# A change to a kernel

A Trainium2 kernel in raw Bass. Each change is traced through the code before it is run; then its result is given, and at the end why.

## The inputs

From the reference program:

~~~python
D_MODEL = 1024
BATCH = 1
SEQ = 512
DEPTH = 2
MEM_LEN = 256
EPS = 1e-6
POS_OFFSET_MAX = 1024
N_GROUPS_MIX = 4
GROUP_W = 256
D_MIX = N_GROUPS_MIX * GROUP_W
MLA_HEADS = 4
MLA_Q_RANK = 256
MLA_KV_RANK = 128
MLA_NOPE = 64
MLA_ROPE = 32
MLA_QK_DIM = MLA_NOPE + MLA_ROPE
MLA_V = GROUP_W // MLA_HEADS
ROPE_THETA = 10000.0
Q_BLOCK = 128
POOL_WINDOWS = (2, 4, 8, 16)
POOL_GROUP = GROUP_W // len(POOL_WINDOWS)
SWA_HEADS = 4
SWA_KV_HEADS = 2
SWA_HEAD_DIM = GROUP_W // SWA_HEADS
SWA_WINDOW = 128
CONV_W = 3
CONV_CH = GROUP_W
A_COLS = MLA_Q_RANK + MLA_KV_RANK + MLA_ROPE
B_COLS = GROUP_W
C_COLS = (SWA_HEADS + 2 * SWA_KV_HEADS) * SWA_HEAD_DIM
D_COLS = 3 * CONV_CH
IN_COLS = A_COLS + B_COLS + C_COLS + D_COLS
XA_HEADS = 4
XA_HEAD_DIM = 64
N_EXPERT_GROUPS = 4
EXPERTS_PER_GROUP = 8
N_EXPERTS = N_EXPERT_GROUPS * EXPERTS_PER_GROUP
TOP_K = 2
D_EXPERT = 256
MOE_BLOCK = 256
kernel_name = "hybrid_parallel_heads_mla_pool_swa_conv_hmoe"
~~~

The reference program's inputs, by name, type and shape:

~~~text
x: float32 [1, 512, 1024]
mem: float32 [1, 256, 1024]
positions: int32 [1, 512]
norm_mix: float32 [2, 1024]
w_in: float32 [2, 1024, 1952]
mla_g_cq: float32 [2, 256]
mla_w_uq: float32 [2, 256, 384]
mla_g_ckv: float32 [2, 128]
mla_w_ukv: float32 [2, 128, 512]
mla_g_q: float32 [2, 96]
mla_g_k: float32 [2, 96]
pool_w: float32 [2, 4, 64, 64]
pool_scale: float32 [2, 256]
swa_g_q: float32 [2, 64]
swa_g_k: float32 [2, 64]
swa_sinks: float32 [2, 4]
conv_w: float32 [2, 3, 256]
conv_b: float32 [2, 256]
mix_out_norm: float32 [2, 1024]
w_mix_out: float32 [2, 1024, 1024]
norm_xa: float32 [2, 1024]
norm_mem: float32 [2, 1024]
xa_w_q: float32 [2, 1024, 256]
xa_w_kv: float32 [2, 1024, 512]
xa_g_q: float32 [2, 64]
xa_g_k: float32 [2, 64]
xa_w_o: float32 [2, 256, 1024]
norm_ffn: float32 [2, 1024]
w_group: float32 [2, 1024, 4]
b_group: float32 [2, 4]
w_expert: float32 [2, 1024, 32]
b_expert: float32 [2, 32]
w_gate: float32 [2, 32, 1024, 256]
w_up: float32 [2, 32, 1024, 256]
w_down: float32 [2, 32, 256, 1024]
~~~

## The kernel

This version passes the check below. Parts that the changes do not touch are left out, as marked.

~~~python
from contextlib import ExitStack
from itertools import cycle
import concourse.bass as bass
from concourse import mybir
import math
import numpy as np
ALU = mybir.AluOpType
ACT = mybir.ActivationFunctionType
F32 = mybir.dt.float32
F32R = mybir.dt.float32r
BF16 = mybir.dt.bfloat16
I32 = mybir.dt.int32
U32 = mybir.dt.uint32
AX_X = mybir.AxisListType.X
P = 128
SEQ = 512
D = 1024
DEPTH = 2
KD = D // P
NT = SEQ // P
# ... lines 21 to 23 left out
GW = 256
HD = 64
QK = 96
ROPE = 32
# ... lines 28 to 35 left out
NG = 4
MIX_ORDER = (0, 1, 3, 2)
NE = 32
EPG = NE // NG
FF = 256
SLOTS = 64
PAIRS = NE // 2
OVF = 16
SORTED = 2 * SEQ + SLOTS
HALVES = 2
NEG = -1e30
BIG = 1e30
HALF = P // 2
# ... lines 49 to 80 left out
        for half in range(2):
# ... lines 82 to 103 left out
    shape = (DEPTH, PAIRS, 2, P, 2, KD // 2, FF)
# ... lines 105 to 113 left out
        self.job = {}
        self.order = []
    def use(self, name, bank, frees=1):
        self.full[bank] += 1
        self.job[name] = (bank, self.full[bank], self.free[bank])
        self.free[bank] += frees
        self.order.append(name)
# ... lines 121 to 128 left out
    kind, _, pair, _ = unit
# ... lines 130 to 146 left out
def dense_plan(units):
# ... lines 148 to 183 left out
    def mix(t, *items):
        for k in items:
            b.use(("mix", t, *MIX_ITEMS[k]), next(ring))
# ... lines 187 to 286 left out
    route(2)
# ... lines 288 to 298 stand in the diff
    for b in (head, step, tail):
        back = b is not head
        b.use(("gu",), 4, frees=2)
        if not back:
            for k in range(2):
# ... lines 304 to 319 stand in the diff
    xa_kv_ready=2 * NM, x_ssq=2, x_rstd=2, xn_ready=NT, hT_ready=2 * NT, hT1_ready=2 * NT, hT2_ready=2 * NT,
# ... lines 321 to 327 stand in the diff
    xhi_ready=NT, xlo_ready=NT, x_final=NT, M_ready=1, exp_arg=1, exp_done=1, route_ready=1, layer_done=1,
)
MOE_COUNTS = dict(gu_half=1, xw_ready=1, Wt_ready=1, silu_ready=1, hh_ready=1, hhT_ready=1, yhi_ready=2, ylo_ready=2)
def build(nc, a, out):
    units = attention_units()
    dense = dense_plan(units)
    head, step, tail = moe_plans()
    ctx = ExitStack()
    with ctx:
# ... lines 337 to 339 left out
        E_BYTES = 3 * 8192
        wgu = [at(f"wgu{s}", [P, 2, 2, KD // 2, 2, FF], F32, 2 * s * E_BYTES) for s in range(2)]
        wdn = [at(f"wdn{s}", [P, 2, 2, D], F32, 2 * s * E_BYTES + 32768) for s in range(2)]
# ... lines 343 to 351 left out
        sqC_ = at("sqC_", [P, 2, SEQ], F32, E_BYTES)
        sqP = at("sqP", [P, 2, SEQ], F32, E_BYTES + 10240)
        windowed = [at("windowed0", [P, SEQ], F32, E_BYTES + 14336), at("windowed1", [P, SEQ], F32, E_BYTES + 4096)]
        sqS = at("sqS", [P, 2, SEQ], F32, E_BYTES + 16384)
        sqM = at("sqM", [P, 2, SEQ], F32, E_BYTES + 20480)
# ... lines 357 to 380 left out
        X = at("X", [P, NT, D], F32, o)
# ... lines 382 to 397 left out
        sqA = at("sqA", [P, 3, SEQ], F32, o + 6144)
# ... lines 399 to 405 left out
        rt = at("rt", [P, 16, NT * NE], F32, o + 8192)
# ... lines 407 to 413 left out
        yhi = at("yhi", [P, 2, D], F32R, late)
        diag = at("diag", [P, 2 * NT, P], F32, late + 4096)
        ranked = at("ranked", [P, 2 * NT, P], F32, late + 12288)
        ylo = at("ylo", [P, 2, D], F32R, late + 8192)
# ... lines 418 to 421 left out
        comb = at("comb", [P, 4, 512], F32, late + 4096)
# ... lines 423 to 428 left out
        Wt = at("Wt", [P, 2, SEQ], F32R, late)
# ... lines 430 to 433 left out
        hhT = at("hhT", [P, 2, P], F32, late + 6144)
        late += 7168
        assert late == o - 8192
        def small(name, shape, dt=F32):
            nonlocal o
            n = int(np.prod(shape[1:])) * (2 if dt == BF16 else 4)
            got = at(name, shape, dt, o)
            o += -(-n // 32) * 32
            return got
# ... lines 443 to 447 left out
        ones16 = small("ones16", [P, P], BF16)
        iota = small("iota", [P, SEQ])
        ones = small("ones", [P, 2])
# ... lines 451 to 473 left out
        stat = small("stat", [P, 32])
        rsq_h = small("rsq_h", [P, 32])
        rsq_t = small("rsq_t", [P, 32])
# ... lines 477 to 483 stand in the diff
        rC = small("rC", [P, NT, 8])
        ssqA = small("ssqA", [P, NT, 8])
# ... lines 486 to 492 stand in the diff
        sink_e = small("sink_e", [P, 2, 4])
# ... lines 494 to 499 left out
        slot_0 = small("slot_0", [P, 1])
        slot = small("slot", [P, 1])
        ws = small("ws", [P, PAIRS])
        wsq = small("wsq", [P, 1])
        M16 = small("M16", [P, NT, NE], BF16)
# ... lines 505 to 507 left out
        ps = ctx.enter_context(nc.psum_tensor("ps", [P, 8, 512], F32))
        S = {n: ctx.enter_context(nc.semaphore(n)) for n in (*LAYER_COUNTS, *MOE_COUNTS)}
# ... lines 510 to 516 left out
        sem = lambda n: ctx.enter_context(nc.semaphore(n))
# ... lines 518 to 523 left out
        comb_kept, comb_added = map(sem, ("comb_kept", "comb_added"))
# ... lines 525 to 527 left out
        def done(l, name, n):
            return l * LAYER_COUNTS[name] + n
        def mdone(l, p, name, n):
            return (l * PAIRS + p) * MOE_COUNTS[name] + n
        def mjob(l, p, name):
            first = isinstance(p, int) and p == 0
# ... lines 534 to 560 left out
        def freed(name):
            return bank_free[dense.job[name][0]]
        def mfreed(name):
            return moe_free[(step if name in step.job else head if name in head.job else tail).job[name][0]]
        def wait_apart(eng, semaphore, value):
            eng.wait_ge(semaphore, value)
            eng.sem_inc(waited, 1)
# ... lines 568 to 591 left out
        def _(sp):
# ... lines 593 to 619 left out
            for l in range(DEPTH):
# ... lines 621 to 665 left out
                with sp.If(n_ovf > 0):
                    multiplied(l, PAIRS - 2, ("down", 1))
                    with sp.Fori(0, n_ovf) as q:
# ... lines 669 to 671 left out
                        row, j = l * PAIRS + e // 2, e % 2
                        for half in range(2):
                            sp.dma_start(wgu[0][:, half, 0].rearrange("p c u n -> p (c u n)"),
                                         expert_rows(wgu_d[half], row, j)).then_inc(ovf_w, 16)
                        sp.dma_start(wdn[0][:, 0].rearrange("p c n -> p (c n)"),
                                     expert_rows(wd_d, row, j)).then_inc(ovf_w, 16)
                    wait_apart(sp, ovf_pe, (before + n_ovf) * OVF_PE)
                multiplied(l, PAIRS - 2, ("down", 1))
# ... lines 680 to 690 stand in the diff
        def _(pool):
# ... lines 692 to 715 left out
            combined, scaled = nc.gpsimd.tensor_tensor, nc.gpsimd.tensor_scalar
            def row(i):
                return rt[:, i, 0:NE]
            table, low = rt[:, 2, 0:4 * OVF], rt[:, 2, 4 * OVF:5 * OVF]
            expert, first, second, split = (table[:, k * OVF:(k + 1) * OVF] for k in range(4))
# ... lines 721 to 769 left out
            for l in range(DEPTH):
# ... lines 771 to 790 stand in the diff
        @block.scalar
        def _(act):
            def copy(dst, src, scale=1.0):
                return nc.scalar.activation(dst, src, ACT.Copy, scale=scale)
# ... lines 795 to 815 left out
            def exponentials(l, unit, u, pr):
                kind, t, _, nk = unit
# ... lines 818 to 847 left out
            for l in range(DEPTH):
# ... lines 849 to 1062 left out
                for t in range(NT):
                    copy(xhi[:, t], X[:, t], scale=rstd_x[:, t:t + 1]).then_inc(S["xhi_ready"], 1)
                act.wait_ge(S["exp_arg"], done(l, "exp_arg", 1))
                nc.scalar.activation(rt[:, 10, 0:NT * NG], rt[:, 10, 0:NT * NG], ACT.Exp)
                nc.scalar.activation(rt[:, 11, 0:NT], rt[:, 11, 0:NT], ACT.Exp)
# ... lines 1068 to 1075 stand in the diff
                    return act.value_load(spans[0:1, bass.ds(e, 1)], min_val=0, max_val=2 * SEQ)
                def from_first(j, s0):
                    copy(xw[:, :, j, 0:SLOTS], xgT[:, :, bass.ds(s0, SLOTS)])
# ... lines 1079 to 1085 left out
                def first_windows(chunks, signal):
# ... lines 1087 to 1090 left out
                    act.nop().then_inc(S[signal], 1)
                def windows_second(p):
                    act.drain()
                    for j in range(2):
# ... lines 1095 to 1103 stand in the diff
                        wait_apart(act, S["G_used"], done(l, "G_used", 2))
                        for j in range(2):
                            from_first(j, first_spans[j])
                    for c in range(0, KD, 2):
                        bank = mfull(act, l, 0, ("sorted", half, c))
                        copy(xgT[:, c, half * SEQ:(half + 1) * SEQ], bank, scale=gains[:, 2, c:c + 1]
                             ).then_inc(mfreed(("sorted", half, c)), 1)
# ... lines 1111 to 1115 left out
                def step_(p, parity, ahead):
# ... lines 1117 to 1136 left out
                    for h in range(2):
                        bank, n, _ = mjob(l, p, ("down", h))
# ... lines 1139 to 1177 left out
        def _(dve):
# ... lines 1179 to 1182 left out
            def mean_eps(dst, src, n):
                ts(dst, src, 1.0 / n, EPS, ALU.mult, ALU.add)
# ... lines 1185 to 1231 left out
            def normalised(l, unit, u, pr):
                kind, _, _, nk = unit
# ... lines 1234 to 1249 left out
            def turned(l, unit, u, pt):
                if turned_banks(unit) == 2:
                    bank = full(dve, l, ("T", unit, 1))
                    w = turned_width(unit)
                    nc.vector.tensor_copy(pt[:, u % 2, 512:512 + w], bank[:, 0:w]).then_inc(freed(("T", unit, 1)), 1)
            def output_gained(l, unit):
                kind, t = unit[:2]
                c = {"mla": 4, "swa": 6}[kind]
                bank = emptied(dve, l, ("O", kind, t))
                tt(yT[:, c:c + 2, t * P:(t + 1) * P], bank[:, 0:2 * P].rearrange("p (c m) -> p c m", c=2),
# ... lines 1260 to 1271 stand in the diff
                    g, h = MIX_ITEMS[k]
                    bank = full(dve, l, ("mix", t, g, h))
                    xh = X[:, t, h * 512:(h + 1) * 512]
                    stt(xh, bank, rstdY[:, g, t:t + 1], xh, ALU.mult, ALU.add).then_inc(freed(("mix", t, g, h)), 1)
# ... lines 1276 to 1285 left out
            def is_first(out_, code, n, op):
                shape = [P, NT, n]
# ... lines 1288 to 1299 left out
            for w in range(4):
                rows = slice((w % 2) * HALF, (w % 2 + 1) * HALF)
                nc.vector.memset(inv_w[rows, w // 2:w // 2 + 1], 1.0 / WINDOWS[w])
                nc.vector.memset(inv_n[rows, w // 2, :], float(WINDOWS[w]))
            def positions_turned():
# ... lines 1305 to 1332 left out
                for c in range(2):
                    stt(inv_n[:, c], iota[:, 0:16], 1.0, inv_n[:, c], ALU.add, ALU.min)
# ... lines 1335 to 1340 stand in the diff
                dve.wait_ge(gains_in, (l + 1) * 16)
                for i in range(l, NM):
                    for h in range(2):
                        bank = full(dve, l, ("memT", i, h))
                        g = gains[:, 3, 4 * h:4 * h + 4].unsqueeze(2).to_broadcast([P, 4, P])
                        tt(hmT[:, 4 * h:4 * h + 4, i * P:(i + 1) * P], bank.rearrange("p (c m) -> p c m", c=4), g,
                           ALU.mult).then_inc(freed(("memT", i, h)), 1)
# ... lines 1348 to 1498 left out
                def pool_out(m):
                    bank = emptied(dve, l, ("pool", m))
                    ts(yT[:, m], bank, pool_s[:, 2 + m:3 + m], None, ALU.mult).then_inc(freed(("pool", m)), 1)
                    signal("yP_ready")
                def key_transposed(t):
                    bank = full(dve, l, ("kAT", t))
                    ts(kTA[0:QK, :, t * P:(t + 1) * P], bank[0:QK].rearrange("p (h m) -> p h m", h=4),
                       g_qk[0:QK, 1:2], None, ALU.mult).then_inc(freed(("kAT", t)), 1)
                    signal("kAT_ready")
                def sums_taken(job):
# ... lines 1509 to 1522 stand in the diff
                        pooled(0)
# ... lines 1524 to 1641 left out
                def r32(i):
                    return rt[:, i].rearrange("p (t e) -> p t e", t=NT)
# ... lines 1644 to 1671 left out
                shape = [P, 2, NT, NE]
# ... lines 1673 to 1681 left out
                def row(i):
                    return rt[:, i, 0:NE]
# ... lines 1684 to 1693 left out
                by_half = "p (g t e) -> p g t e"
                ranked_from = bank[:, 0:NT * NE].rearrange(by_half, g=HALVES, e=NE)
                counted = bank[:, NT * NE:]
                n_lists = HALVES * NE
                nc.vector.tensor_tensor_scan(rt[:, 4, 1:n_lists], counted[:, 0:n_lists - 1],
                                             rt[:, 2, NT:NT + n_lists - 1], 0.0, ALU.add, ALU.add)
                dve.drain()
                lists = rt[:, 4, 0:n_lists].rearrange("p (g e) -> p g e", g=HALVES)
# ... lines 1702 to 1708 stand in the diff
                    stt(xlo[:, t], X[:, t], rstd_x[:, t:t + 1], xhi[:, t].bitcast(F32), ALU.mult, ALU.subtract)
                    signal("xlo_ready")
                def one_hot(t):
# ... lines 1712 to 1717 left out
                    stt(hot, iota[:], place[:, 1, t:t + 1], hot.bitcast(F32), ALU.is_equal, ALU.add)
# ... lines 1719 to 1730 stand in the diff
                        ts(xgT[:, c, half * SEQ:(half + 1) * SEQ], bank, gains[:, 2, c:c + 1], None,
                           ALU.mult).then_inc(mfreed(("sorted", half, c)), 1)
# ... lines 1733 to 1770 left out
                def placed():
                    shape = [P, 2 * NT, P]
                    tt(diag[:], ident[:].unsqueeze(1).to_broadcast(shape),
                       flat(srel).unsqueeze(2).to_broadcast(shape), ALU.mult)
                    nc.vector.memset(all_ones, 1.0)
# ... lines 1776 to 1792 stand in the diff
                    dve.drain()
                    stt(Wt[:, parity], places[:, 1], slot[:], W1[:], ALU.is_equal, ALU.add)
                    dve.drain()
                    ts(slot[:], slot[:], float(P), None, ALU.add)
                    signal("Wt_ready")
# ... lines 1798 to 1814 stand in the diff
                        slot_weights()
                        dve.wait_ge(S["places_ready"], done(l, "places_ready", 2))
                        spread(parity)
                    for h in range(2):
                        dve.wait_ge(S["yhi_ready"], mdone(l, p, "yhi_ready", h + 1))
                        bank = ps[:, step.job["down", h][0], :]
                        c = slice(h * 512, (h + 1) * 512)
                        stt(ylo[:, parity, c], bank, ws[:, bass.ds(p, 1)], yhi[:, parity, c].bitcast(F32),
                            ALU.mult, ALU.subtract).then_inc(mfreed(("down", h)), 1)
# ... lines 1824 to 1826 left out
                one_hot(1)
# ... lines 1828 to 1840 stand in the diff
                placed()
                chosen(rank_k, rank)
# ... lines 1843 to 1850 left out
                step_(PAIRS - 1, 1, True)
# ... lines 1852 to 1860 stand in the diff
                    ts(srel[:], srel[:], -float(NE * SLOTS), None, ALU.add)
                    with dve.Fori(0, n_ovf) as q:
# ... lines 1863 to 1897 left out
                        for part in range(2):
                            dve.wait_ge(ovf_pe, tile * OVF_PE + 5 + part)
                            for n in range(4 * part, 4 * part + 4):
                                xh = X[:, n // 2, (n % 2) * 512:(n % 2 + 1) * 512]
# ... lines 1902 to 1905 left out
        def _(pe):
# ... lines 1907 to 1913 left out
            def filled(name):
                return bank_full[dense.job[name][0]]
            def mbank_of(l, p, name):
                bank, _, before = mjob(l, p, name)
                pe.wait_ge(moe_free[bank], before + 1)
                return ps[:, bank, :]
            def mfilled(name):
                return moe_full[(step if name in step.job else head if name in head.job else tail).job[name][0]]
# ... lines 1922 to 2025 left out
            def sums(bank, n, sq, tiles):
                for t in tiles:
                    last = mm(bank[:, n:n + 1], sq[:, t * P:(t + 1) * P], ones[:, 0:1], start=True, stop=True)
                    n += 1
                return last
            pe.wait_ge(ident_ready, 1)
            for l in range(DEPTH):
# ... lines 2033 to 2065 left out
                for i in range(NM):
# ... lines 2067 to 2070 left out
                    last.then_inc(filled(("kxT", i)), 1)
# ... lines 2072 to 2074 left out
                for t in range(NT):
                    pe.wait_ge(S["qC_ready"], done(l, "qC_ready", t + 1))
                    bank = bank_of(l, ("cT", t))
                    for c in range(3):
# ... lines 2079 to 2090 stand in the diff
                channels(l, ("B", 0), ring1, 0, (("stA",), latent_sums))
                def heads(t):
# ... lines 2093 to 2095 left out
                    mm(bank[:, 0:384], cqT[:, 1, q], w_uq[:, 1, :], start=False, stop=True
                       ).then_inc(filled(("qA", t)), 1)
                    bank = bank_of(l, ("kvA", t))
                    mm(bank, cqT[:, 2, q], w_ukv[:], start=True, stop=True).then_inc(filled(("kvA", t)), 1)
# ... lines 2100 to 2114 left out
                def between(n):
# ... lines 2116 to 2141 left out
                    if n == 7:
                        channels(l, ("D", 4), ring0, P)
                        pe.wait_ge(S["sqS_joined"], done(l, "sqS_joined", 1))
                        bank = bank_of(l, ("stY", 0))
                        sums(bank, 8, sqS[:, 0], range(NT))
                    if n == 8:
                        pe.wait_ge(S["sqP_joined"], done(l, "sqP_joined", 1))
                        pooled_bank = ps[:, dense.job["stY", 0][0], :]
                        def pooled_sums(_, c):
                            if c < NT:
                                last = sums(pooled_bank, c, sqP[:, 0], [c])
# ... lines 2153 to 2176 stand in the diff
                        mix(0, 4, 5, 6, 7)
                def mix(t, *items):
                    for k in items:
                        g, h = MIX_ITEMS[k]
                        if k == 0:
                            pe.wait_ge(S["yO_ready"], done(l, "yO_ready", NT))
                        if k == 3:
                            pe.wait_ge(S["yO_ready"], done(l, "yO_ready", NT + t + 1))
                        bank = bank_of(l, ("mix", t, g, h))
                        w = (ring1, ring0)[h]
                        for j in range(2):
                            c = 2 * g + j
                            last = mm(bank, yT[:, c, t * P:(t + 1) * P], w[:, c, 0:512], start=j == 0, stop=j == 1)
                        last.then_inc(filled(("mix", t, g, h)), 1)
# ... lines 2191 to 2223 left out
                def project(t, h):
# ... lines 2225 to 2230 left out
                    last.then_inc(filled(("wo", t, h)), 1)
                def route(t):
                    pe.wait_ge(S["hT2_ready"], done(l, "hT2_ready", 2 * t + 2))
                    bank = bank_of(l, ("route", t))
                    for c in range(KD):
                        last = mm(bank[:, 0:36], hT[:, c, t * P:(t + 1) * P], w_rt[:, c, :],
# ... lines 2237 to 2247 stand in the diff
                mix(1, 2, 3, 4, 5, 6, 7)
                query(0)
# ... lines 2250 to 2296 left out
                per = NT // HALVES
                for t in range(NT):
                    first = t // per * per
                    for j in range(first, t + 1):
                        mm(bank[:, t * NE:(t + 1) * NE], (earlier16 if j == t else ones16)[:], M16[:, j, :],
# ... lines 2302 to 2309 stand in the diff
                    half, inner = t // per, t % per
                    wait_apart(pe, S["xhi_ready"], done(l, "xhi_ready", t + 1))
# ... lines 2312 to 2317 left out
                    for c in range(KD):
# ... lines 2319 to 2321 left out
                        last = mm(bank, xlo[:, t, c::KD], hot, start=False, stop=inner == per - 1)
                        if inner == per - 1:
# ... lines 2324 to 2336 stand in the diff
                    pe.wait_ge(S["place_ready"], done(l, "place_ready", 1))
                    for k in range(2):
                        bank = mbank_of(l, 0, ("places", k))
                        mm(bank, all_ones, diag[:, NT * k:NT * (k + 1), :], start=True, stop=True
                           ).then_inc(mfilled(("places", k)), 1)
# ... lines 2342 to 2348 left out
                def step_(p, parity, back):
                    first = isinstance(p, int) and p == 0
# ... lines 2351 to 2355 left out
                    for c in range(KD):
                        if first and c == KD // 2:
                            pe.wait_ge(S["xw_ready"], mdone(l, 0, "xw_ready", 1))
                        if c % (KD // 2) == 0:
                            pe.wait_ge(gu_in[parity][2 * c // KD], uses_before(l, p, parity) * 16 + 16)
                        for j in range(2):
                            r = slice(j * SLOTS, (j + 1) * SLOTS)
                            last = mm(bank[r], xw[:, c, j, 0:SLOTS], wgu[parity][:, 2 * c // KD, j, c % (KD // 2)],
# ... lines 2364 to 2374 stand in the diff
                    bank = mbank_of(l, p, ("hhT",))
                    for c in range(2):
# ... lines 2377 to 2383 stand in the diff
                    pe.wait_ge(S["hhT_ready"], mdone(l, p, "hhT_ready", 1))
# ... lines 2385 to 2394 stand in the diff
                    step_(2 * i + 1, 1, True)
# ... lines 2396 to 2399 left out
                before = pe.value_load(ovf[0:1, 1:2], min_val=0, max_val=DEPTH * OVF)
# ... lines 2401 to 2407 stand in the diff
                        wait_apart(pe, ovf_dve, tile * OVF_DVE + 1)
# ... lines 2409 to 2461 left out
~~~

## The check

Each version is built for the chip and then run in the instruction-level simulator with its race detector on. The run must end, and the outputs must be finite and agree with the reference within bounds. A version can fail by a data race, a semaphore race, a deadlock, NaN or inf, wrong values, a read of memory that it has not written, or a refusal by the build. The simulator fills memory that was never written with NaN and refuses most reads of bytes that still belong to an earlier tile.

## Change 1, to the kernel above

~~~diff
--- before.py
+++ after.py
@@ -288,11 +288,15 @@
     route(3)
     b.use(("rank",), 1)
     return b
-LAST_ORDER = (0, 2, 4, 6, 1, 3, 5, 7)
-BY_POOL = (0, 4, 1)
+WINDOW = SLOTS // 2
+ROUNDS = ((2, 1), (0, 3), (1, 2))
+BACK_BANKS = {(2, 0): 0, (1, 0): 1, (0, 0): 2, (3, 0): 3, (2, 1): 5, (1, 1): 7, (0, 1): 2, (3, 1): 3}
+LAST_ORDER = ((0, 0), (3, 0), (1, 0), (2, 0), (1, 1), (3, 1), (0, 1), (2, 1))
+BY_POOL = ((0, 0), (2, 0), (0, 1))
+def row_place(quarter):
+    return quarter % 2, quarter // 2 * WINDOW
 def moe_plans():
     head, step, tail = Banks(), Banks(), Banks()
-    back_banks = (0, 1, 2, 3, 5)
     for half in range(HALVES):
         for c in range(KD):
             head.use(("sorted", half, c), (c + KD // 2) % KD)
@@ -304,16 +308,15 @@
                 b.use(("places", k), k)
             b.use(("wslot",), 2)
         if back:
-            for n in range(5):
-                b.use(("comb", n), back_banks[n])
+            for half in range(2):
+                for t in (2, 1, 0, 3):
+                    b.use(("comb", (t, half)), BACK_BANKS[t, half])
         b.use(("hhT",), 4)
-        if back:
-            for n in range(5, 8):
-                b.use(("comb", n), back_banks[n - 5])
         for h in range(2):
             b.use(("down", h), 6 + h, frees=2)
-    for k, n in enumerate(LAST_ORDER):
-        tail.use(("last comb", n), back_banks[k % 5])
+    for half in range(2):
+        for t in (2, 1, 0, 3):
+            tail.use(("last comb", (t, half)), BACK_BANKS[t, half])
     return head, step, tail
 LAYER_COUNTS = dict(
     mem_ssq=1, mem_rstd=1, hmT_ready=2 * NM, kx_squared=NM, kx_ready=NM,
@@ -321,7 +324,7 @@
     uC_copied=NT, uC_reduced=NT, qC_ready=NT, cT_ready=2 * NT, sqA_ready=3, cqT_ready=3,
     sA_ready=1, u_ready=2, u_free=2, pooled_ready=2, qkA_copied=NT,
     qkA_ready=NT, qAT_ready=NT, kAT_ready=NT, c_ready=2, z_done=2, yD_ready=2,
-    sqP_ready=2, sqS_joined=1, sqP_joined=1, sqC_ready=2, sqO_ready=2 * NT, yP_ready=2, yC_ready=2, yO_ready=2 * NT,
+    sqP_ready=2, sqA_joined=1, sqS_joined=1, sqP_joined=1, sqM_joined=3, sqC_joined=1, sqC_ready=2, sqO_ready=2 * NT, yP_ready=2, yC_ready=2, yO_ready=2 * NT,
     max_ready=14, p_ready=14, pn_ready=14, x1_updated=NT, x2_updated=NT, G_ready=NT, G_used=2,
     xgT_act=KD, xgT_dve=KD, xw_half=1, spans_ready=1, params_free=1, place_ready=1, ranked_ready=1, places_ready=2, ws_ready=1, rank_read=1, rank_kept=1,
     qx_ready=NT, qx_squared=NT, xq_ssq=NT, qx_reduced=NT, qxT_ready=NT, oTx_ready=NT, lg_ready=NT,
@@ -477,7 +480,6 @@
         ssq_x = small("ssq_x", [P, NT])
         ssq_q = small("ssq_q", [P, NT])
         lg = small("lg", [P, NT, 36])
-        ssqG = small("ssqG", [P, NG, NT])
         rstd_x = small("rstd_x", [P, NT])
         ssq_kr = small("ssq_kr", [P, NT])
         sA = small("sA", [P, NT, 2])
@@ -486,7 +488,7 @@
         rope_t = small("rope_t", [P, 4, ROPE])
         stat6 = small("stat6", [P, 24])
         mem_s = small("mem_s", [P, 2, NM])
-        ssqY = small("ssqY", [P, 8, NT])
+        ssqY = small("ssqY", [P, NG, NT])
         rstdY = small("rstdY", [P, NG, NT])
         neg_max = small("neg_max", [P, 2, 4])
         den = small("den", [P, 2, 4])
@@ -680,11 +682,10 @@
             n_ovf = sp.value_load(ovf[0:1, 0:1], min_val=0, max_val=OVF - 1)
             with sp.If(n_ovf > 0):
                 sp.wait_ge(S["layer_done"], DEPTH + 1)
-            for t in (1, 2, 0, 3):
-                if t > 0:
-                    sp.wait_ge(S["x_final"], t)
-                if t != 1 and t != 3:
-                    sp.wait_ge(comb_added, 2 if t == 2 else 3)
+            for t, finals, added in ((3, 1, 0), (1, 2, 0), (2, 3, 2), (0, 3, 3)):
+                sp.wait_ge(S["x_final"], finals)
+                if added:
+                    sp.wait_ge(comb_added, added)
                 sp.dma_start(out_d[:, t], X[:, t]).then_inc(x_out, 16)
             sp.wait_ge(x_out, NT * 16)
         @block.gpsimd
@@ -771,20 +772,29 @@
                 wait_apart(pool, S["layer_done"], l + 1)
                 load(w_uq[:], lay("mla_w_uq", l).rearrange("l (c p) n -> p (l c) n", p=P))
                 load(w_ukv[:], lay("mla_w_ukv", l).rearrange("l p n -> p (l n)"))
+                def joined(squares, cols, signal):
+                    combined(squares[:, 0, cols], squares[:, 0, cols], squares[:, 1, cols], ALU.add)
+                    pool.drain()
+                    pool.nop().then_inc(S[signal], 1)
+                wait_apart(pool, S["sqA_ready"], done(l, "sqA_ready", 2))
+                joined(sqA, slice(0, SEQ), "sqA_joined")
                 wait_apart(pool, S["sqO_ready"], done(l, "sqO_ready", NT))
-                combined(sqS[:, 0], sqS[:, 0], sqS[:, 1], ALU.add)
-                pool.drain()
-                pool.nop().then_inc(S["sqS_joined"], 1)
+                joined(sqS, slice(0, SEQ), "sqS_joined")
                 wait_apart(pool, S["sqP_ready"], done(l, "sqP_ready", 2))
-                combined(sqP[:, 0], sqP[:, 0], sqP[:, 1], ALU.add)
-                pool.drain()
-                pool.nop().then_inc(S["sqP_joined"], 1)
+                joined(sqP, slice(0, SEQ), "sqP_joined")
+                wait_apart(pool, S["sqO_ready"], done(l, "sqO_ready", NT + 2))
+                joined(sqM, slice(0, 2 * P), "sqM_joined")
+                wait_apart(pool, S["sqC_ready"], done(l, "sqC_ready", 2))
+                joined(sqC_, slice(0, SEQ), "sqC_joined")
+                for t in range(2, NT):
+                    wait_apart(pool, S["sqO_ready"], done(l, "sqO_ready", NT + t + 1))
+                    joined(sqM, slice(t * P, (t + 1) * P), "sqM_joined")
                 wait_apart(pool, S["params_free"], l + 2)
                 overflow_table()
                 if l == DEPTH - 1:
                     for k, n in enumerate(BY_POOL):
                         wait_apart(pool, comb_kept, k + 1)
-                        xh = X[:, n // 2, (n % 2) * 512:(n % 2 + 1) * 512]
+                        xh = X[:, n[0], n[1] * 512:(n[1] + 1) * 512]
                         combined(xh, comb[:, k], xh, ALU.add)
                         pool.drain()
                         pool.nop().then_inc(comb_added, 1)
@@ -1068,8 +1078,8 @@
                 act.drain()
                 act.nop().then_inc(S["exp_done"], 1)
                 act.wait_ge(S["rank_read"], done(l, "rank_read", 1))
-                copy(rt[:, 0:2].rearrange("p a b -> p (a b)")[:, 0:NT * NE + HALVES * NE],
-                     ps[:, dense.job["rank",][0], 0:NT * NE + HALVES * NE]).then_inc(freed(("rank",)), 1)
+                copy(rt[:, 0:2].rearrange("p a b -> p (a b)"),
+                     ps[:, dense.job["rank",][0], 0:2 * NT * NE]).then_inc(freed(("rank",)), 1)
                 act.drain()
                 act.nop().then_inc(S["rank_kept"], 1)
                 def first_span(e):
@@ -1095,9 +1105,9 @@
                         from_second(j, second_span(2 * p + j))
                     act.drain()
                     act.nop().then_inc(S["xw_ready"], 1)
-                wait_apart(act, S["spans_ready"], done(l, "spans_ready", 1))
                 for half in range(HALVES):
                     if half == 1:
+                        wait_apart(act, S["spans_ready"], done(l, "spans_ready", 1))
                         first_spans = [first_span(j) for j in range(2)]
                         second_spans = [second_span(j) for j in range(2)]
                         act.wait_ge(S["xgT_dve"], done(l, "xgT_dve", KD // 2))
@@ -1260,12 +1270,9 @@
                    g_out[:, c:c + 2].unsqueeze(2).to_broadcast([P, 2, P]), ALU.mult).then_inc(freed(("O", kind, t)), 1)
                 signal("yO_ready")
             def group_rstd(first, n):
-                v = ssqY[:].rearrange("p (g m) t -> p g m t", m=2)
                 g = slice(first, first + n)
                 dve.drain()
-                tt(ssqG[:, g], v[:, g, 0], v[:, g, 1], ALU.add)
-                dve.drain()
-                mean_eps(stat[:, 0:NT * n], ssqG[:, g].rearrange("p g t -> p (g t)"), GW)
+                mean_eps(stat[:, 0:NT * n], ssqY[:, g].rearrange("p g t -> p (g t)"), GW)
                 rsqrt(rstdY[:, g].rearrange("p g t -> p (g t)"), stat[:, 0:NT * n], NT * n)
             def mixed(l, t, *items):
                 for k in items:
@@ -1335,6 +1342,10 @@
                 dve.drain()
                 nc.vector.reciprocal(inv_n[:], inv_n[:])
                 ts(past[:, 0:7], iota[:, 1:8], float(SLOTS), None, ALU.mult)
+                for quarter in (1, 2):
+                    j, first_slot = row_place(quarter)
+                    rows = slice(quarter * WINDOW, (quarter + 1) * WINDOW)
+                    ts(slot_0[rows], slot_0[rows], float(j * SLOTS + first_slot - quarter * WINDOW), None, ALU.add)
                 ts(descending[:], iota[:, 0:NE], -1.0, 2.0 * NE, ALU.mult, ALU.add)
                 dve.drain()
             for l in range(DEPTH):
@@ -1509,14 +1520,12 @@
                     bank = full(dve, l, ("stY", job))
                     if job == 0:
                         nc.vector.tensor_copy(ssqY[:, 0], bank[:, 0:NT])
-                        last = nc.vector.tensor_copy(ssqY[:, 6], bank[:, 8:8 + NT])
+                        last = nc.vector.tensor_copy(ssqY[:, 3], bank[:, 8:8 + NT])
                     if job == 1:
-                        nc.vector.tensor_copy(ssqY[:, 2:4], bank[:, 0:8].rearrange("p (c t) -> p c t", c=2))
-                        last = nc.vector.tensor_copy(ssqY[:, 4:6, 0:3],
-                                                     bank[:, 8:14].rearrange("p (c t) -> p c t", c=2))
+                        nc.vector.tensor_copy(ssqY[:, 1], bank[:, 0:NT])
+                        last = nc.vector.tensor_copy(ssqY[:, 2, 0:3], bank[:, NT:NT + 3])
                     if job == 2:
-                        last = nc.vector.tensor_copy(ssqY[:, 4:6, 3:4],
-                                                     bank[:, 0:2].rearrange("p (c t) -> p c t", c=2))
+                        last = nc.vector.tensor_copy(ssqY[:, 2, 3:4], bank[:, 0:1])
                     last.then_inc(freed(("stY", job)), 1)
                 def before_sums(n):
                     if n == 0:
@@ -1702,7 +1711,11 @@
                 tt(rt[:, 5].rearrange(by_half, g=HALVES, e=NE), ranked_from,
                    lists.unsqueeze(2).to_broadcast([P, HALVES, NT // HALVES, NE]), ALU.add)
                 signal("rank_read")
-                rank, first_count, counts = r32(0), row(1), rt[:, 1, 2 * NE:3 * NE]
+                rank = r32(0)
+                count_0, count_1, first_tile, third_tile = (rt[:, 1, k * NE:(k + 1) * NE] for k in range(4))
+                kept_0, kept_1, room, over_0 = (rt[:, 9, k * NE:(k + 1) * NE] for k in range(4))
+                start_0, start_1, base_1 = (rt[:, 4, k * NE:(k + 1) * NE] for k in range(3))
+                counts = first_tile
                 chosen(dest, r32(5), slice(0, NT // HALVES))
                 def low_part(t):
                     dve.wait_ge(S["xhi_ready"], done(l, "xhi_ready", t + 1))
@@ -1719,12 +1732,37 @@
                     signal("G_ready")
                 def list_spans():
                     dve.wait_ge(S["rank_kept"], done(l, "rank_kept", 1))
-                    ts(rt[:, 4, n_lists:n_lists + NE], first_count, float(SLOTS), None, ALU.min)
-                    tt(counts, first_count, rt[:, 1, NE:2 * NE], ALU.add)
-                    tt(rank[:, 2:4], rank[:, 2:4], first_count.unsqueeze(1).to_broadcast([P, 2, NE]), ALU.add)
+                    ts(kept_0, first_tile, float(WINDOW), -float(WINDOW), ALU.is_gt, ALU.mult)
+                    stt(kept_1, third_tile, float(WINDOW), count_1, ALU.add, ALU.min)
+                    dve.drain()
+                    stt(kept_0, kept_0, float(SLOTS), count_0, ALU.add, ALU.min)
+                    dve.drain()
+                    ts(room, kept_0, -1.0, float(SLOTS), ALU.mult, ALU.add)
+                    tt(over_0, count_0, kept_0, ALU.subtract)
+                    dve.drain()
+                    tt(kept_1, kept_1, room, ALU.min)
+                    dve.drain()
+                    ts(base_1, kept_1, -1.0, float(SLOTS), ALU.mult, ALU.add)
                     dve.drain()
                     nc.vector.tensor_copy(spans, rt[:, 4, 0:3 * NE])
                     signal("spans_ready")
+                def slot_ranks():
+                    by_list = [P, HALVES, NT // HALVES, NE]
+                    limit = rt[:, 9, 0:2 * NE].rearrange("p (g e) -> p g e", g=HALVES).unsqueeze(2).to_broadcast(by_list)
+                    jump = rt[:, 9, 2 * NE:4 * NE].rearrange("p (g e) -> p g e", g=HALVES).unsqueeze(2).to_broadcast(by_list)
+                    moved = rt[:, 5].rearrange(by_half, g=HALVES, e=NE)
+                    tt(moved, rt[:, 0].rearrange(by_half, g=HALVES, e=NE), limit, ALU.is_ge)
+                    tt(count_1, count_1, kept_1, ALU.subtract)
+                    ts(count_0, over_0, float(SLOTS), None, ALU.add)
+                    tt(start_0, start_0, room, ALU.subtract)
+                    tt(start_1, start_1, kept_1, ALU.add)
+                    dve.drain()
+                    tt(moved, moved, jump, ALU.mult)
+                    tt(rank[:, 2:4], rank[:, 2:4], base_1.unsqueeze(1).to_broadcast([P, 2, NE]), ALU.add)
+                    tt(counts, count_0, count_1, ALU.add)
+                    dve.drain()
+                    tt(rank, rank, r32(5), ALU.add)
+                    dve.drain()
                 def sorted_gain(half):
                     for c in range(1, KD, 2):
                         bank = mfull(dve, l, 0, ("sorted", half, c))
@@ -1776,17 +1814,20 @@
                     nc.vector.tensor_copy(slot[:], slot_0[:])
                     signal("place_ready")
                 def ranks_shown():
-                    for j in range(2):
-                        half = slice(j * SLOTS, (j + 1) * SLOTS)
-                        shape = [P, 2 * NT, SLOTS]
-                        tt(ranked[:, :, half], iota[:, 0:SLOTS].unsqueeze(1).to_broadcast(shape),
+                    for quarter in range(4):
+                        _, first_slot = row_place(quarter)
+                        shape = [P, 2 * NT, WINDOW]
+                        tt(ranked[:, :, quarter * WINDOW:(quarter + 1) * WINDOW],
+                           iota[:, first_slot:first_slot + WINDOW].unsqueeze(1).to_broadcast(shape),
                            flat(rank_k).unsqueeze(2).to_broadcast(shape), ALU.is_equal)
                     signal("ranked_ready")
                 def slot_weights():
                     bank = mfull(dve, l, 0, ("wslot",))
                     w = bank[:, 0:NE].rearrange("p (a j) -> p j a", j=2)
-                    nc.vector.tensor_copy(ws[0:HALF], w[0:HALF, 0])
-                    nc.vector.tensor_copy(ws[HALF:P], w[HALF:P, 1]).then_inc(mfreed(("wslot",)), 1)
+                    for quarter in range(4):
+                        rows = slice(quarter * WINDOW, (quarter + 1) * WINDOW)
+                        last = nc.vector.tensor_copy(ws[rows], w[rows, row_place(quarter)[0]])
+                    last.then_inc(mfreed(("wslot",)), 1)
                     signal("ws_ready")
                 def spread(parity):
                     ts(W1[:], places[:, 0], slot[:], None, ALU.is_equal)
@@ -1798,17 +1839,18 @@
                 def bring_back(p, what, which):
                     for n in which:
                         bank = mfull(dve, l, p, (what, n))
-                        xh = X[:, n // 2, (n % 2) * 512:(n % 2 + 1) * 512]
+                        xh = X[:, n[0], n[1] * 512:(n[1] + 1) * 512]
                         tt(xh, bank, xh, ALU.add).then_inc(mfreed((what, n)), 1)
                 def step_(p, parity, back):
                     if back:
                         spread(parity)
+                        bring_back(p, "comb", ((0, 0), (3, 0)))
                     dve.wait_ge(S["silu_ready"], mdone(l, p, "silu_ready", 1))
                     bank = ps[:, step.job[("gu",)][0], :]
                     tt(hh[:], bank[:, FF:2 * FF], silu[:], ALU.mult).then_inc(mfreed(("gu",)), 1)
                     signal("hh_ready")
                     if back:
-                        bring_back(p, "comb", range(8))
+                        bring_back(p, "comb", ((1, 0), (2, 0), (1, 1), (0, 1), (3, 1), (2, 1)))
                     else:
                         ranks_shown()
                         signal("params_free")
@@ -1828,13 +1870,14 @@
                 low_part(1)
                 chosen(dest, r32(5), slice(NT // HALVES, NT))
                 ts(dest_2[:], dest[:], -float(SEQ), None, ALU.add)
-                list_spans()
                 one_hot(2)
                 low_part(2)
+                list_spans()
                 nc.vector.memset(xgT[:, :, 2 * SEQ:SORTED], 0.0)
                 sorted_gain(0)
                 low_part(3)
                 one_hot(3)
+                slot_ranks()
                 tiles_past()
                 sorted_gain(1)
                 padded_places()
@@ -1852,9 +1895,9 @@
                 if l < DEPTH - 1:
                     bring_back(PAIRS - 1, "last comb", LAST_ORDER)
                 else:
-                    bring_back(PAIRS - 1, "last comb", [n for n in LAST_ORDER[0:NT] if n not in BY_POOL])
-                    for t in range(1, NT):
-                        bring_back(PAIRS - 1, "last comb", LAST_ORDER[NT + t:NT + t + 1])
+                    bring_back(PAIRS - 1, "last comb", ((3, 0), (1, 0)))
+                    for t in (3, 1, 2):
+                        bring_back(PAIRS - 1, "last comb", ((t, 1),))
                         signal("x_final")
                     dve.wait_ge(comb_added, len(BY_POOL))
                 with dve.If(n_ovf > 0):
@@ -2079,12 +2122,12 @@
                         last = flip(bank[:, c * P:(c + 1) * P], qkC[:, t, c * P:(c + 1) * P])
                     last.then_inc(filled(("cT", t)), 1)
                 pe.wait_ge(S["sqA_ready"], done(l, "sqA_ready", 3))
+                pe.wait_ge(S["sqA_joined"], done(l, "sqA_joined", 1))
                 ring1_wait(pe, l, 4)
                 def latent_sums(bank, c):
                     for t in range(2 * c, min(2 * c + 2, NT)):
                         q = slice(t * P, (t + 1) * P)
-                        mm(bank[:, 2 * t:2 * t + 1], sqA[:, 0, q], ones[:, 0:1], start=True, stop=False)
-                        mm(bank[:, 2 * t:2 * t + 1], sqA[:, 1, q], ones[:, 0:1], start=False, stop=True)
+                        mm(bank[:, 2 * t:2 * t + 1], sqA[:, 0, q], ones[:, 0:1], start=True, stop=True)
                         last = mm(bank[:, 2 * t + 1:2 * t + 2], sqA[:, 2, q], ones[:, 0:1], start=True, stop=True)
                         if t == NT - 1:
                             last.then_inc(filled(("stA",)), 1)
@@ -2153,24 +2196,20 @@
                                 if c == NT - 1:
                                     last.then_inc(filled(("stY", 0)), 1)
                         channels(l, ("D", 5), ring0, GW + P, (None, pooled_sums))
-                        pe.wait_ge(S["sqC_ready"], done(l, "sqC_ready", 1))
-                        pe.wait_ge(S["sqO_ready"], done(l, "sqO_ready", NT + 2))
+                        pe.wait_ge(S["sqM_joined"], done(l, "sqM_joined", 1))
                         bank = bank_of(l, ("stY", 1))
-                        sums(bank, 0, sqC_[:, 0], range(NT))
-                        for k in range(2):
-                            sums(bank, 8 + 3 * k, sqM[:, k], range(2))
+                        sums(bank, NT, sqM[:, 0], range(2))
                     if n == 9:
-                        pe.wait_ge(S["sqC_ready"], done(l, "sqC_ready", 2))
-                        pe.wait_ge(S["sqO_ready"], done(l, "sqO_ready", 2 * NT - 1))
-                        bank = ps[:, dense.job["stY", 1][0], :]
-                        sums(bank, NT, sqC_[:, 1], range(NT))
-                        for k in range(2):
-                            last = sums(bank, 10 + 3 * k, sqM[:, k], [2])
-                        last.then_inc(filled(("stY", 1)), 1)
                         ring1_wait(pe, l, 9)
                         pe.wait_ge(S["yP_ready"], done(l, "yP_ready", 2))
+                        mix(0, 0, 1)
+                        pe.wait_ge(S["sqC_joined"], done(l, "sqC_joined", 1))
+                        bank = ps[:, dense.job["stY", 1][0], :]
+                        sums(bank, 0, sqC_[:, 0], range(NT))
+                        pe.wait_ge(S["sqM_joined"], done(l, "sqM_joined", 2))
+                        sums(bank, NT + 2, sqM[:, 0], [2]).then_inc(filled(("stY", 1)), 1)
                         pe.wait_ge(S["yC_ready"], done(l, "yC_ready", 2))
-                        mix(0, 0, 1, 2)
+                        mix(0, 2)
                     if n == 10:
                         mix(0, 3)
                         ring0_wait(pe, l, 8)
@@ -2237,11 +2276,9 @@
                                   start=c == 0, stop=c == KD - 1)
                     last.then_inc(filled(("route", t)), 1)
                 def tail_sums():
-                    pe.wait_ge(S["sqO_ready"], done(l, "sqO_ready", 2 * NT))
+                    pe.wait_ge(S["sqM_joined"], done(l, "sqM_joined", 3))
                     bank = bank_of(l, ("stY", 2))
-                    for k in range(2):
-                        last = sums(bank, k, sqM[:, k], range(3, NT))
-                    last.then_inc(filled(("stY", 2)), 1)
+                    sums(bank, 0, sqM[:, 0], range(3, NT)).then_inc(filled(("stY", 2)), 1)
                 mix(1, 0, 1)
                 tail_sums()
                 transpose_tile(l, 1, 0)
@@ -2302,8 +2339,11 @@
                            start=j == first, stop=j == t)
                 for half in range(HALVES):
                     for j in range(per):
-                        last = mm(bank[:, (NT + half) * NE:(NT + half + 1) * NE], ones16[:], M16[:, half * per + j, :],
-                                  start=j == 0, stop=j == per - 1)
+                        mm(bank[:, (NT + half) * NE:(NT + half + 1) * NE], ones16[:], M16[:, half * per + j, :],
+                           start=j == 0, stop=j == per - 1)
+                for half in range(HALVES):
+                    n = NT + HALVES + half
+                    last = mm(bank[:, n * NE:(n + 1) * NE], ones16[:], M16[:, half * per, :], start=True, stop=True)
                 last.then_inc(filled(("rank",)), 1)
                 pe.wait_ge(S["rank_kept"], done(l, "rank_kept", 1))
                 for t in range(NT):
@@ -2324,13 +2364,19 @@
                             last.then_inc(mfilled(("sorted", half, c)), 1)
                     if inner < per - 1:
                         last.then_inc(S["G_used"], 1)
-                def bring_back(p, what, which, parity):
-                    for n in which:
-                        bank = mbank_of(l, p, (what, n))
-                        w = Wt[:, parity, (n // 2) * P:(n // 2 + 1) * P]
-                        c = slice((n % 2) * 512, (n % 2 + 1) * 512)
-                        mm(bank, w, yhi[:, parity, c], start=True, stop=False)
-                        mm(bank, w, ylo[:, parity, c], start=False, stop=True).then_inc(mfilled((what, n)), 1)
+                def bring_back(p, what, half, rounds, parity):
+                    c = slice(half * 512, (half + 1) * 512)
+                    for r in rounds:
+                        for part, y in enumerate((yhi, ylo)):
+                            for window, t in enumerate(ROUNDS[r]):
+                                first, final = r < 2 and part == 0, r > 0 and part == 1
+                                name = (what, (t, half))
+                                bank = mbank_of(l, p, name) if first else ps[:, BACK_BANKS[t, half], :]
+                                rows = slice(window * HALF, (window + 1) * HALF)
+                                last = mm(bank, Wt[rows, parity, t * P:(t + 1) * P], y[rows, parity, c],
+                                          start=first, stop=final)
+                                if final:
+                                    last.then_inc(mfilled(name), 1)
                 def uses_before(l, p, parity):
                     return l * (PAIRS // 2) + (p // 2 if isinstance(p, int) else i + (1 if parity == 0 else 0))
                 def slot_places():
@@ -2364,11 +2410,14 @@
                                       start=c == 0, stop=c == KD - 1)
                         if c == KD // 2 - 1:
                             last.then_inc(S["gu_half"], 1)
+                            if back:
+                                pe.wait_ge(S["ylo_ready"], mdone(l, p, "ylo_ready", 0))
+                                pe.wait_ge(S["Wt_ready"], mdone(l, p, "Wt_ready", 0))
+                                bring_back(p, "comb", 0, (0, 1), 1 - parity)
                     last.then_inc(mfilled(("gu",)), 1)
                     if back:
-                        pe.wait_ge(S["ylo_ready"], mdone(l, p, "ylo_ready", 0))
-                        pe.wait_ge(S["Wt_ready"], mdone(l, p, "Wt_ready", 0))
-                        bring_back(p, "comb", range(5), 1 - parity)
+                        bring_back(p, "comb", 0, (2,), 1 - parity)
+                        bring_back(p, "comb", 1, (0, 1), 1 - parity)
                     else:
                         slot_places()
                     pe.wait_ge(S["hh_ready"], mdone(l, p, "hh_ready", 1))
@@ -2377,7 +2426,7 @@
                         last = flip(bank[:, c * P:(c + 1) * P], hh[:, c::2])
                     last.then_inc(mfilled(("hhT",)), 1)
                     if back:
-                        bring_back(p, "comb", range(5, 8), 1 - parity)
+                        bring_back(p, "comb", 1, (2,), 1 - parity)
                     else:
                         slot_weights()
                     pe.wait_ge(dn_in[parity], uses_before(l, p, parity) * 16 + 16)
@@ -2385,10 +2434,11 @@
                     for h in range(2):
                         bank = mbank_of(l, p, ("down", h))
                         for c in range(2):
-                            for j in range(2):
-                                r = slice(j * SLOTS, (j + 1) * SLOTS)
-                                last = mm(bank[r], hhT[:, c, r], wdn[parity][:, j, c, h * 512:(h + 1) * 512],
-                                          start=c == 0, stop=c == 1)
+                            for quarter in range(4):
+                                j, first_slot = row_place(quarter)
+                                slots = slice(j * SLOTS + first_slot, j * SLOTS + first_slot + WINDOW)
+                                last = mm(bank[quarter * WINDOW:(quarter + 1) * WINDOW], hhT[:, c, slots],
+                                          wdn[parity][:, j, c, h * 512:(h + 1) * 512], start=c == 0, stop=c == 1)
                         last.then_inc(mfilled(("down", h)), 1)
                 step_(0, 0, False)
                 with pe.Fori(0, PAIRS // 2 - 1) as i:
@@ -2401,7 +2451,7 @@
                 pe.wait_ge(S["Wt_ready"], mdone(l, PAIRS, "Wt_ready", 0))
                 for h in range(2):
                     pe.wait_ge(S["ylo_ready"], mdone(l, PAIRS - 1, "ylo_ready", h + 1))
-                    bring_back(PAIRS - 1, "last comb", LAST_ORDER[h * NT:(h + 1) * NT], 1)
+                    bring_back(PAIRS - 1, "last comb", h, range(3), 1)
                 with pe.If(n_ovf > 0):
                     with pe.Fori(0, n_ovf) as q:
                         tile = before + q
~~~

### Trace

1. Hunks in order.
 - Plan: `BACK_BANKS`, `ROUNDS` and `row_place` are new. Comb jobs are named `(t, half)` on banks 0, 1, 2, 3, 5, 7.
 - Counts and buffers: `sqA_joined`, `sqM_joined`, `sqC_joined` added, `ssqG` dropped, `ssqY` is now `[P, NG, NT]`.
 - sp: output order 3, 1, 2, 0.
 - pool: three more kinds of join, and `BY_POOL` pairs.
 - act: copies 256 rank columns, and waits for `spans_ready` later.
 - dve: `slot_0` shifted for quarters 1 and 2, stY copies, `list_spans`, new `slot_ranks`, `ranks_shown`, `slot_weights`, comb order.
 - pe: joined sums, mix split around `yC_ready`, tile 0 and tile 2 counts, half-row comb matmuls, comb inside gu, down by quarters.

2. Does each comb tile get all its rows? `ROUNDS` gives tile 2 window 0 in round 0 and window 1 in round 2. Tile 1 gets window 1, then window 0. Tile 0 gets only rows 0:64, and tile 3 only rows 64:128. Quarter 0 is `(0,0)`, 1 is `(1,0)`, 2 is `(0,32)`, 3 is `(1,32)`, so rows 0:64 are slots 0..31 of both experts and rows 64:128 are slots 32..63. Tile 0 must therefore stay below slot 32, and tile 3 at 32 or above.

3. Limits. `kept_0` is `(first_tile > 32) * -32`, then `+64`, then `min(count_0)`. With 40 tokens in tile 0 it is 32. With 20 in tile 0 and 50 in all it is 50, and tile 0 has ranks 0..19. `kept_1 = min(third_tile + 32, count_1, room)` and `base_1 = 64 - kept_1`. The first tile 3 token sits at `base_1 + third_tile >= 32`. Both limits hold.

4. Tokens not kept. For half 0, rank >= `kept_0` adds `room`, giving 64 or more. For half 1, r + `base_1` + `over_0` starts at 64 + `over_0`, with no collision. `counts` is 64 + `over_0` + count_1 - `kept_1`, which exceeds 64 exactly when something overflows. Source positions: start_0 - room + rank gives start_0 + r. With split 64 + `over_0`, start_1 + `kept_1` + (rank - split) gives start_1 + r. The overflow reader is left out, but these identities match such a table.

5. Same-engine order. `kept_0` is drained before its second write and again before `room`. `kept_1` is drained before the min with `room`, and again before `base_1`. The product `moved * jump` follows a drain, and so does the final add. `spans` is copied before `start_0` changes. `chosen(dest, r32(5), ...)` for the second half precedes `slot_ranks`, which overwrites rt row 5. The Trainium skill's page VectorE: DVE Perf Modes warns that pipeline flush alone does not make a read-after-write safe; the drains stand at each such pair. Other users of rt row 9 are left out.

6. Are the new count columns written? PE writes n = 6 and 7 from `M16[:, 0]` and `M16[:, 2]`, columns 192:256. The act copy takes 256 columns, so rt row 1 is four lists of 32. All are filled before ("rank",) is signalled.

7. Slot numbers. Rows 32:64 get +32, so 64..95. Rows 64:96 get -32, so 32..63. Rows 96:128 stay 96..127. This equals j*64 + slot. Down takes hhT columns j*64 + first_slot into rows quarter*32, whose starts 0, 32, 64, 96 are legal column tiles. Each quarter has its own quadrant, so its `start` clears only its own bits. `ranked` and `ws` use the same map. Any overflow use of `slot_0` is in omitted lines.

8. Accumulation and row tiles. Round 0 starts banks 0 and 1, round 1 starts and stops banks 2 and 3, round 2 continues banks 1 and 0 from the other row tile. Can two row tiles meet in one bank? PSUM — Partial Sum Buffer in the Trainium skill warns that they must not overlap. Within a round the two windows write different banks. Between window 1 into bank 1 (round 0) and window 0 into bank 1 (round 2) come two further matmuls on each row tile; matmuls complete in program order, so the earlier write has ended. In `step_` full-height gu matmuls or flips also stand between. The suspicion closes.

9. Can step p block? PE does gu c = 0..3, waits for ylo of p-1 and Wt count p (made by the spread of p-1), then rounds 0 and 1. Those need banks 2 and 3, freed by (0,1) and (3,1) of the step before. DVE takes (0,0) and (3,0) before `silu_ready`, so half 1 round 1 finds banks 2 and 3 free and PE reaches `hh_ready`. After hhT, round 2 fills (1,1) and (2,1). DVE's order (1,0), (2,0), (1,1) frees bank 7 for ("down", 1). There is no cycle. In bank 7 the planned order is comb then down, as PE issues it.

10. Last layer. PE finals in half 0 are 0, 3, then 1, 2; in half 1 the same. DVE's (3,0), (1,0), then (3,1), (1,1), (2,1) finish tiles 3, 1, 2. Pool adds (0,0), (2,0), (0,1). sp waits finals 1; 2; 3 with added 2; 3 with added 3. Each output tile is complete. `LAST_ORDER` takes banks 2 and 3 half 0 first.

11. Joined sums. Pool joins A, S, P, M tiles 0 and 1, C, M2, M3. PE waits `sqA_joined` 1, `sqM_joined` 1, `sqC_joined` 1, `sqM_joined` 2, then 3. Each is behind inputs that PE formerly awaited itself. A drain precedes each nop's increment. Whether the first two `sqA_ready` increments are chunks 0 and 1 is in omitted lines. `ssqY` groups 0, 3, 1, 2 are all written in columns 0..3; job 1 writes three columns of group 2 and job 2 the fourth.

12. The mix split: `mix(0, 0, 1)` now precedes the wait on `yC_ready`. Does item 0 or 1 read the conv channels, group 1? `MIX_ORDER = (0, 1, 3, 2)` could suggest that item 1 is group 1; the definition of `MIX_ITEMS` is left out. Item 0 awaits yO at NT and item 3 awaits NT + t + 1. That, with yC awaited just before item 2, fits conv at item 2, but does not prove it. The bank of ("stY", 1), still open across items 0 and 1, is also in omitted plan lines. Both remain open risks.

13. Weighing. The slot arithmetic, drains, bank counts and output order all close. The riskiest new access that closes is the comb from half the rows; `stt(kept_1, third_tile, float(WINDOW), count_1, ALU.add, ALU.min)` and its partner for `kept_0` close it. Should the version fail, the first place would be the conv read in the split mix, as a data race. The printed lines establish no fault, so a pass is forecast.

Verdict before the run: it passes the check (chance of passing: 69 in 100).

### Result

The version failed with a data race.

~~~text
RaceCondition: Single-core race (core 0)
READ(dest_2_167) without proper synchronization with prior op WRITE(dest_2_167) which is DVE instruction #542, but this READ is only synchronized with DVE instructions through #541.
Prior Instruction I-4725 : DVE TensorScalarPtr out=[dt.float32@dest_2_167_set:[[8, 128], [1, 8]]] in=[dt.float32@dest_166_set:[[8, 128], [1, 8]], -512] op0=AluOpType.add reverse0=False op1=AluOpType.bypass reverse1=False apply_transpose=False is_tensor_scalar_addr=False is_scalar_tensor_tensor=False is_tensor_tensor_scan=False negate_second_output=False 
Current Instruction I-4726 : DVE TensorScalarPtr out=[dt.float32r@G_122_set+1024:[[1536, 128], [1, 512]]] in=[dt.float32@iota_134_set:[[512, 128], [1, 512]], dt.float32@dest_2_167_set+2:[[8, 128], [1, 1]]] op0=AluOpType.is_equal reverse0=False op1=AluOpType.bypass reverse1=False apply_transpose=False is_tensor_scalar_addr=False is_scalar_tensor_tensor=False is_tensor_tensor_scan=False negate_second_output=False 
~~~

## Why change 1 failed

Another version passed the same check. Against the failing version:

~~~diff
--- before.py
+++ after.py
@@ -330,7 +330,7 @@
     qx_ready=NT, qx_squared=NT, xq_ssq=NT, qx_reduced=NT, qxT_ready=NT, oTx_ready=NT, lg_ready=NT,
     xhi_ready=NT, xlo_ready=NT, x_final=NT, M_ready=1, exp_arg=1, exp_done=1, route_ready=1, layer_done=1,
 )
-MOE_COUNTS = dict(gu_half=1, xw_ready=1, Wt_ready=1, silu_ready=1, hh_ready=1, hhT_ready=1, yhi_ready=2, ylo_ready=2)
+MOE_COUNTS = dict(gu_half=1, one_window=4, xw_ready=1, Wt_ready=1, silu_ready=1, hh_ready=1, hhT_ready=1, yhi_ready=2, ylo_ready=2)
 def build(nc, a, out):
     units = attention_units()
     dense = dense_plan(units)
@@ -1870,6 +1870,7 @@
                 low_part(1)
                 chosen(dest, r32(5), slice(NT // HALVES, NT))
                 ts(dest_2[:], dest[:], -float(SEQ), None, ALU.add)
+                dve.drain()
                 one_hot(2)
                 low_part(2)
                 list_spans()
@@ -2366,7 +2367,10 @@
                         last.then_inc(S["G_used"], 1)
                 def bring_back(p, what, half, rounds, parity):
                     c = slice(half * 512, (half + 1) * 512)
+                    of = p - 1 if what == "comb" else p
                     for r in rounds:
+                        if r == 2:
+                            wait_apart(pe, S["one_window"], mdone(l, of, "one_window", 2 * half + 2))
                         for part, y in enumerate((yhi, ylo)):
                             for window, t in enumerate(ROUNDS[r]):
                                 first, final = r < 2 and part == 0, r > 0 and part == 1
@@ -2377,6 +2381,8 @@
                                           start=first, stop=final)
                                 if final:
                                     last.then_inc(mfilled(name), 1)
+                                if r == 0 and part == 1:
+                                    last.then_inc(S["one_window"], 1)
                 def uses_before(l, p, parity):
                     return l * (PAIRS // 2) + (p // 2 if isinstance(p, int) else i + (1 if parity == 0 else 0))
                 def slot_places():
~~~

The change moves `list_spans()` from directly before `one_hot(2)` to after `low_part(2)`. On the DVE queue, `ts(dest_2[:], dest[:], -float(SEQ), None, ALU.add)` (I-4725, #542) is now followed at once by the first instruction of `one_hot(2)` (I-4726). That instruction reads column 2 of `dest_2` as its per-partition scalar. It is synchronized only through #541, so the read races with the write.

In the passing kernel the same two lines were protected by the `dve.drain()` inside `list_spans()`, which ran between them. That drain was placed for the span rows, but it also ordered `dest_2`.

The repair inserts `dve.drain()` between the `ts` and `one_hot(2)`. This cures the fault: the Trainium skill's page "PSUM — Partial Sum Buffer" says a drain waits for the engine to go fully idle.

The deciding rule is in the message and in "VectorE: DVE Perf Modes": queue order and the automatic flush do not make a same-engine read-after-write safe. That page measured a `[P,1]` statistic, used as the next op's scalar operand, as stale in every element of every trial. This pair has the same shape with a `ts` as producer, so a chip would likely be harmed too; not run.

The trace in hindsight. No step visited the new neighbours of `one_hot(2)`. Step 1 listed `list_spans` and left out that its call moved. Step 5 then quoted the right warning, but "the drains stand at each such pair" was checked only inside `list_spans` and `slot_ranks`. The call-order hunk printed `ts(dest_2[:], ...)`, the removed `list_spans()` and `one_hot(2)` in a row. The old body of `list_spans` showed the drain that left with it. The opening of `one_hot`, with its first instruction and the exact operand, was unprinted, but the name `dest_2`, made for the second half's tiles, pointed to tile 2.

Step 8 counted correctly: four matmuls, two on each row tile, stand between the bank 1 writes of rounds 0 and 2. Its close was too strong. Completion in program order does not show that one write has ended before another starts, and the PSUM page leaves different row tiles in one bank to software synchronization. The message shows no fault there. The version that passed also adds a `one_window` increment on round 0's last matmuls and a PE wait on it before round 2; the two runs do not show whether the check needs that wait, and it does not touch `dest_2`.

Step 12's open risks were not faults in the run that passed. Step 13 was false where it counted the drains as closed and said that the printed lines establish no fault, and its first suspect, the conv read in the split mix, was not the reported race.

To carry over. When a call that contains a `dve.drain()` is moved, look at the DVE instructions left adjacent at its old place, and check each write followed by a read there, above all a result used as the next op's per-partition scalar.
